# A change to a kernel

A Trainium2 kernel in raw Bass. Each change is traced through the code before it is run; then its result is given, and at the end why.

## The inputs

From the reference program:

~~~python
D_MODEL = 2048
BATCH = 1
SEQ = 256
DEPTH = 1
CHUNK = 64
N_META = 16
CONV_WIDTH = D_MODEL // 2
CONV_GROUPS = 8
CONV_KERNEL = 31
HEAD_DIM = 128
N_DELTA_HEADS = (D_MODEL // 2) // HEAD_DIM
DELTA_WIDTH = N_DELTA_HEADS * HEAD_DIM
SHORT_CONV = 4
MIX_WIDTH = CONV_WIDTH + DELTA_WIDTH
N_GROUPS = 4
EXPERTS_PER_GROUP = 8
N_EXPERTS = N_GROUPS * EXPERTS_PER_GROUP
TOP_K = 2
D_EXPERT = 512
EPS = 1e-6
IN_COLS = 2 * CONV_WIDTH + 4 * DELTA_WIDTH + 2 * N_DELTA_HEADS
kernel_name = 'hybrid_conformer_deltanet_hmoe'
_drawn_inputs = setup_inputs
def setup_inputs(seed: int = 0) -> dict:
    key = jax.random.key(seed)
    ks = jax.random.split(key, 24)
    f32 = jnp.float32
    def nrm(k, shape, scale):
        return jax.random.normal(k, shape, f32) * scale
    dt = jnp.exp(jax.random.uniform(ks[9], (DEPTH, N_DELTA_HEADS), f32, math.log(1e-3), math.log(1e-1)))
    return {
        'x': nrm(ks[0], (BATCH, SEQ, D_MODEL), 1.0),
        'meta': nrm(ks[1], (N_META, D_MODEL), 1.0),
        'attn_norm': 1.0 + nrm(ks[2], (DEPTH, D_MODEL), 0.02),
        'w_in': nrm(ks[3], (DEPTH, D_MODEL, IN_COLS), D_MODEL ** -0.5),
        'conv_dw_w': nrm(ks[4], (DEPTH, CONV_KERNEL, CONV_WIDTH), CONV_KERNEL ** -0.5),
        'conv_dw_b': nrm(ks[5], (DEPTH, CONV_WIDTH), 0.02),
        'conv_ln_g': 1.0 + nrm(ks[6], (DEPTH, CONV_WIDTH), 0.02),
        'conv_ln_b': nrm(ks[7], (DEPTH, CONV_WIDTH), 0.02),
        'short_conv_w': nrm(ks[8], (DEPTH, SHORT_CONV, 3 * DELTA_WIDTH), SHORT_CONV ** -0.5),
        'a_log': jnp.log(jax.random.uniform(ks[10], (DEPTH, N_DELTA_HEADS), f32, 1.0, 16.0)),
        'dt_bias': dt + jnp.log(-jnp.expm1(-dt)),
        'delta_norm_g': 1.0 + nrm(ks[11], (DEPTH, HEAD_DIM), 0.02),
        'w_out': nrm(ks[12], (DEPTH, MIX_WIDTH, D_MODEL), MIX_WIDTH ** -0.5),
        'ffn_norm': 1.0 + nrm(ks[13], (DEPTH, D_MODEL), 0.02),
        'w_group': nrm(ks[14], (DEPTH, D_MODEL, N_GROUPS), D_MODEL ** -0.5),
        'b_group': nrm(ks[15], (DEPTH, N_GROUPS), 0.01),
        'w_router': nrm(ks[16], (DEPTH, D_MODEL, N_EXPERTS), D_MODEL ** -0.5),
        'b_router': nrm(ks[17], (DEPTH, N_EXPERTS), 0.01),
        'w_gate': nrm(ks[18], (DEPTH, N_EXPERTS, D_MODEL, D_EXPERT), D_MODEL ** -0.5),
        'w_up': nrm(ks[19], (DEPTH, N_EXPERTS, D_MODEL, D_EXPERT), D_MODEL ** -0.5),
        'w_down': nrm(ks[20], (DEPTH, N_EXPERTS, D_EXPERT, D_MODEL), D_EXPERT ** -0.5),
        'final_norm': 1.0 + nrm(ks[21], (D_MODEL,), 0.02),
    }
def setup_inputs(seed=0):
    import zlib
    import numpy as np
    out = dict(_drawn_inputs(seed))
    spreads = {}
    factors = {'attn_norm': 3.403,
     'conv_ln_g': 12.531,
     'conv_ln_b': 24.536,
     'delta_norm_g': 3.714,
     'ffn_norm': 2.875,
     'b_group': 177.141,
     'b_router': 5.294,
     'final_norm': 21.144,
     'conv_dw_b': 3.368}
    for name, (base, spread) in spreads.items():
        noise = np.random.default_rng([zlib.crc32(name.encode()), seed]).standard_normal(out[name].shape)
        drawn = base * np.exp(spread * noise) if base else spread * noise
        out[name] = jnp.asarray(drawn.astype(out[name].dtype))
    for name, factor in factors.items():
        out[name] = (out[name] * factor).astype(out[name].dtype)
    return out
~~~

## The kernel

This version passes the check below. Parts that the changes do not touch are left out, as marked.

~~~python
from contextlib import ExitStack
import concourse.bass as bass
import numpy as np
from concourse import mybir
F32 = mybir.dt.float32
I32 = mybir.dt.int32
U32 = mybir.dt.uint32
ALU = mybir.AluOpType
ACT = mybir.ActivationFunctionType
AX = mybir.AxisListType.X
P = 128
D = 2048
KD = D // P
META = 16
SEQ = 256
# ... lines 16 to 28 left out
CAP = 64
# ... lines 30 to 33 left out
BIG = 4096
BANK = 512
PAIRS = NE // 2
HISTORY = TAPS - 1 - META
C_ID, C_UP, C_LOW, C_SUP, C_ONE, C_I64, C_I32, C_FOLD = 0, 128, 256, 384, 512, 640, 704, 736
C_END = 736 + 36
LEVELS = [1, 2, 4, 8, 16, 32, 64]
CHUNKS = [(0, META), (META, P), (META + P, P)]
GROUPS = [(c, hh) for hh in range(2) for c in range(3)]
def shape_constants():
    i, j = np.arange(P)[:, None], np.arange(P)[None, :]
    cst = np.zeros((P, C_END), np.float32)
    cst[:, C_ID:C_ID + P] = i == j
    cst[:, C_UP:C_UP + P] = i <= j
    cst[:, C_LOW:C_LOW + P] = i > j
    cst[:, C_SUP:C_SUP + P] = i < j
    cst[:, C_ONE:C_ONE + P] = 1
    cst[:, C_I64:C_I64 + CAP] = np.arange(CAP)
    cst[:, C_I32:C_I32 + NE] = np.arange(NE)
    cst[:, C_FOLD:C_FOLD + 36] = i % CAP == np.arange(36)
    masks = np.zeros((P, len(LEVELS), P), np.float32)
    for n, b in enumerate(LEVELS):
        masks[:, n] = (i // (2 * b) == j // (2 * b)) & (i // b % 2 == 1) & (j // b % 2 == 0)
    return cst, masks.reshape(P, -1)
def n_levels(c):
    return 4 if c == 0 else 7
def delta_events(engine, c):
    halves = [(f"a{v}", f"b{v}") for v in range(1, n_levels(c))]
    if engine == "pe":
        return ["turn", "decay", "lvl0"] + [x for h in halves for x in h] + ["solve", "apply"] + (["back"] if c else [])
    if engine == "act":
        return ["turn", "decay"] + (["att"] if c else []) + [h[0] for h in halves] + ["solve"] + (["norm"] if c else [])
    if engine == "dve":
        return ["turn", "decay"] + (["att"] if c else []) + ["lvl0"] + [h[1] for h in halves] + ["apply"] + \
            (["scale", "back"] if c else [])
    masks = [f"mask{v}" for v in range(n_levels(c))]
    return (["keys"] if c < 2 else []) + masks[:2] + (["scores"] if c else []) + masks[2:3] + \
        (["fade"] if c == 1 else []) + masks[3:]
def delta_counts(engine):
    at, n = {}, 0
    for g in GROUPS:
        for e in delta_events(engine, g[0]):
# ... lines 76 to 81 stand in the diff
    [("b", 4), ("a", 4), ("z", 0), ("z", 4)]
def tile_order():
    tiles, b = [], 0
    while b < len(BLOCKS):
        kind, first = BLOCKS[b]
        if kind == "b":
            tiles += [(k, first + j, b + i, j) for two in ((0, 1), (2, 3)) for i, k in enumerate("ba") for j in two]
            b += 2
        else:
            tiles += [(kind, first + j, b, j) for j in range(4)]
            b += 1
    return tiles
TILES = tile_order()
LAST_C = [max(n for n, tl in enumerate(TILES) if tl[0] == "c" and tl[1] % 8 // 4 == hh) for hh in range(2)]
C_ORDER = [tl[1] for tl in TILES if tl[0] == "c"]
TILES_THROUGH = [1 + max(n for n, tl in enumerate(TILES) if tl[2] == b) for b in range(len(BLOCKS))]
K_ORDER = list(range(8, 16)) + list(range(8))
FREED = [1 if s % 4 == 3 else len(BLOCKS) // 3 + 1 for s in range(SLOTS)]
SLOT_USES = len(BLOCKS) // 3 + 1
N_FIRST, N_ROWS, N_LATER = 7, 3, 10
PAUSE_AFTER = {"turn": 1, "apply": 1}
def step_slots():
    slots = [False] * (4 * len(TILES))
    q, half = 0, -1
    for c, hh in GROUPS:
        if hh != half:
            q, half = max(q, 4 * (LAST_C[hh] + 1) + 2), hh
        for event in delta_events("pe", c):
            if q < len(slots):
                slots[q] = True
            q += 1 + PAUSE_AFTER.get(event, 0)
    return [slots[i:i + 4] for i in range(0, len(slots), 4)]
STEP_SLOTS = step_slots()
SQUARES_AFTER = 7
WARM = 6
UT_BY_DVE, UT_BY_ACT = (0, 1, 2, 4, 6), (3, 5, 7)
GATHER_FIRST = (5, 6, 4, 7)
SCALED_BY_ACT, STORE_ORDER = (4, 5), (0, 1, 2, 3, 4, 6, 5, 7)
SCATTER_BANKS, LAST_SCATTER_BANKS = (2, 7, 5, 6), (2, 7)
TAPS_BEFORE = 11
TAPS_BETWEEN = 2
def hybrid_kernel(nc, x, meta, attn_norm, w_in, conv_dw_w, conv_dw_b, conv_ln_g, conv_ln_b, short_conv_w,
                  a_log, dt_bias, delta_norm_g, w_out, ffn_norm, w_group, b_group, w_router, b_router,
                  w_gate, w_up, w_down, final_norm, cst_in, masks_in, out):
    with ExitStack() as ctx:
# ... lines 127 to 137 left out
        masks = sb("masks", len(LEVELS) * P)
# ... lines 139 to 141 left out
        w_rt = sb("w_rt", KD * 36 + CAP - 36)
# ... lines 143 to 158 left out
        mask3 = masks[:, :].rearrange("p (l n) -> p l n", n=P)
# ... lines 160 to 171 left out
        k_tok, r_tok, scratch, decay, att, ug, x_inv, y_inv = (temp(n) for n in range(8))
        state = region_s[:, 0:1024].rearrange("p (h n) -> p h n", h=8)
        lmask = [temp(2, region_s), lmask1.rearrange("p (h n) -> p h n", h=4)]
        w_tok = lmask[1]
# ... lines 176 to 191 left out
        hidT = region_s[:, 1024:1536].rearrange("p (x k c) -> p x k c", x=2, c=CAP)
# ... lines 193 to 280 left out
        delta_pe = sem("delta_pe")
        delta_act = sem("delta_act")
        delta_dve = sem("delta_dve")
        delta_pool = sem("delta_pool")
# ... lines 285 to 337 left out
        def m4(ap):
            return ap.unsqueeze(1).to_broadcast([ap.shape[0], 4, ap.shape[1]])
        bk = [b_[:, :].rearrange("p (h n) -> p h n", h=4) for b_ in banks]
# ... lines 341 to 343 left out
        def column(i):
            c = (0, 2, 1, 3)[i % 4]
            return slice(BANK * c, BANK * (c + 1))
# ... lines 347 to 354 left out
        def read_rounds(eng):
            eng.wait_ge(plan_ready, 1)
            return eng.value_load(rounds_i[0:1, 0:1], min_val=1, max_val=SEQ // CAP)
        @block.sync
        def _(sp):
# ... lines 360 to 375 left out
            for b in range(len(BLOCKS)):
# ... lines 377 to 384 left out
                for g in range(4):
# ... lines 386 to 388 left out
                    elif b >= 3:
# ... lines 390 to 406 left out
            sp.wait_ge(delta_dve, DVE_AT[(GROUPS[-1], "back")])
# ... lines 408 to 410 left out
            def load_a(e, ahead, u, x_, again=False):
# ... lines 412 to 414 left out
                elif again:
# ... lines 416 to 485 left out
        def _(pe):
            mm, tr = nc.tensor.matmul, nc.tensor.transpose
            pe.wait_ge(warm_zeroed, 1)
            for _ in range(WARM):
                mm(banks[7], region_h[:, 0:P], region_h[:, P:P + BANK], start=True, stop=True)
# ... lines 491 to 509 left out
            def gate_products():
                pe.wait_ge(later_loaded, 16 * N_LATER)
                for k in range(KD):
                    last = mm(banks[4][0:16, 0:T], w_ba[:, 16 * k:16 * (k + 1)], uT[:, k, :], start=k == 0, stop=k == KD - 1)
# ... lines 514 to 519 left out
            def decay_sums():
                pe.wait_ge(gate_dve, 6)
                for c, (t0, m) in enumerate(CHUNKS):
                    o = 24 * c
                    mm(banks[6][0:m, o:o + 8], upper[0:m, 0:m], gdec[0:m, c, :], start=True, stop=True)
                    mm(banks[6][0:m, o + 8:o + 16], lower[0:m, 0:m], gdec[0:m, c, :], start=True, stop=True)
                    last = mm(banks[6][:, o + 16:o + 24], ones[0:m, :], gdec[0:m, c, :], start=True, stop=True)
                last.then_inc(gsum_done, 1)
            def project(n, b, j, width):
                if n >= 2:
                    pe.wait_ge((tile_read0, tile_read1)[n % 2], n // 2)
                for g in range(4):
# ... lines 532 to 539 left out
                    for k in range(4):
                        last = mm(banks[n % 2][:, 0:width], slot[s][:, 512 * k + P * j:512 * k + P * (j + 1)],
# ... lines 542 to 544 left out
                    elif j == 3:
                        last.then_inc(slot_free[s], 1)
                    yield
            def delta():
                pe.wait_ge(gexp_ready, 9)
                prev = None
                for g in GROUPS:
                    c, hh = g
                    t0, m = CHUNKS[c]
                    heads = [(j, 4 * hh + j) for j in range(4)]
                    pe.wait_ge(silu_done, QKV // 2 * (hh + 1))
                    q_, k_, v_ = (lambda h, o=o: raw[:, o + h, SHORT - 1 + t0:SHORT - 1 + t0 + m] for o in (0, 8, 16))
                    if prev:
                        pe.wait_ge(delta_dve, DVE_AT[(prev, delta_events("dve", prev[0])[-1])])
                        pe.wait_ge(delta_act, ACT_AT[(prev, delta_events("act", prev[0])[-1])])
                    for j, h in heads:
                        tr(bk[2][0:m, j, :], k_(h), ident)
                        tr(bk[3][0:m, j, :], v_(h), ident)
                        if c:
                            tr(bk[4][0:m, j, :], q_(h), ident)
                        last = mm(bk[5][0:m, j, 0:m], k_(h), k_(h), start=True, stop=True)
                    last.then_inc(delta_pe, 1)
                    yield
                    pe.wait_ge(delta_dve, DVE_AT[(g, "turn")])
                    pe.wait_ge(delta_act, ACT_AT[(g, "turn")])
                    for j, h in heads:
                        last = mm(bk[6][0:m, j, 0:m], ug[0:m, j, 0:m], lower[0:m, 0:m], start=True, stop=True)
                    if c:
                        mm(banks[7][0:m, :], lower[0:m, 0:m], ug[0:m, :, 0:m], start=True, stop=True)
                        for j, h in heads:
                            last = mm(bk[2][0:m, j, 0:m], k_(h), q_(h), start=True, stop=True)
                    last.then_inc(delta_pe, 1)
                    yield
                    pe.wait_ge(delta_pool, POOL_AT[(g, "mask0")])
                    for j, h in heads:
                        last = tr(bk[3][0:m, j, 0:m], lmask[0][0:m, j, 0:m], ident[0:m, 0:m])
                    if c:
                        pe.wait_ge(delta_dve, DVE_AT[(g, "att")])
                        for j, h in heads:
                            mm(bk[5][:, j, :], k_(h), state[:, h, :], start=True, stop=True)
                            last = mm(bk[2][:, j, :], q_(h), state[:, h, :], start=True, stop=True)
                    last.then_inc(delta_pe, 1)
                    yield
                    for v in range(1, n_levels(c)):
# ... lines 589 to 604 stand in the diff
                    for j, h in heads:
                        last = mm(bk[7][0:m, j, :], y_inv[0:m, j, 0:m], r_tok[0:m, j, :], start=True, stop=True)
                    last.then_inc(delta_pe, 1)
                    yield
                    pe.wait_ge(delta_act, ACT_AT[(g, "solve")])
                    pe.wait_ge(delta_pool, POOL_AT[(g, "scores" if c else "keys")])
                    for j, h in heads:
                        if c < 2:
                            last = mm(bk[6][:, j, :], k_tok[0:m, j, :], w_tok[0:m, j, :], start=True, stop=True)
                        if c:
                            last = mm(bk[4][:, j, :], att[0:m, j, 0:m], w_tok[0:m, j, :], start=True, stop=True)
                    last.then_inc(delta_pe, 1)
                    yield
                    if c:
                        pe.wait_ge(delta_dve, DVE_AT[(g, "scale")])
                        for j, h in heads:
                            last = tr(bk[3][:, j, :], o_tok[:, j, :], ident)
                        last.then_inc(delta_pe, 1)
                        yield
                    prev = g
            steps = delta()
            for n, (kind, _, b, j) in enumerate(TILES):
                for quarter, _ in enumerate(project(n, b, j, SEQ if kind == "z" else T)):
                    if STEP_SLOTS[n][quarter]:
                        next(steps, None)
                if n == 2:
                    turn_rows()
                if n == 10:
                    gate_products()
                if n == 11:
                    gate_turns()
                if n == 14:
                    decay_sums()
            for _ in steps:
                pass
            def project_out(t, chunks, quarters=range(4)):
                for n_k in chunks:
                    if n_k < SLOTS:
                        pe.wait_ge(slot_full[n_k], 16 * SLOT_USES)
                    else:
                        pe.wait_ge(extra_full[n_k - SLOTS], 16)
                    k = K_ORDER[n_k]
                    if k < 8 and t == 0 and k % 2 == 0:
                        pe.wait_ge(mix_done, k // 2 + 1)
                    for q in quarters:
                        last = mm(banks[4 * t + q], mixT[:, k, P * t:P * (t + 1)], w_slots[n_k][:, BANK * q:BANK * (q + 1)],
# ... lines 651 to 664 left out
            def router_product(t, g):
# ... lines 666 to 671 left out
                for k in range(4):
                    n, side = 4 * g + k, CAP * (k % 2)
                    last = mm(banks[2][side:side + CAP, P * t:P * (t + 1)], w_rt[:, 36 * n:36 * n + CAP], uTf[g % 2][:, k, :],
                              start=n < 2, stop=n >= KD - 2)
                last.then_inc(logit_part, 1)
            def router_logits(t):
                pe.wait_ge(logits_copied, t + 1)
                mm(logits_tok[t], lgT[:, P * t:P * (t + 1)], fold, start=True, stop=True).then_inc(logits_turned, 1)
# ... lines 680 to 691 left out
            pe.wait_ge(delta_dve, DVE_AT[(GROUPS[-1], "back")])
            for _ in project_out(0, range(4), (2, 3)):
                pass
            for i in range(4):
                pe.wait_ge(conv_tap, 2 * TAPS * (i + 1))
                mm(banks[4 + i], ones, mixT[:, 2 * i:2 * i + 2, :], start=True, stop=True).then_inc(ln_pe, 1)
            for _ in project_out(0, range(4, SQUARES_AFTER)):
                pass
            for i in range(4):
                pe.wait_ge(ln_act, i + 1)
                mm(banks[4 + i], ones, ln_sq[i], start=True, stop=True).then_inc(ln_pe, 1)
# ... lines 703 to 718 left out
            mm(ranks[:, 0:NE], supper, oh1[:, 0, :], start=True, stop=True)
            mm(ranks[:, NE:2 * NE], ones, oh1[:, 0, :], start=True, stop=False).then_inc(ranks_done, 1)
# ... lines 721 to 731 left out
            def first_gather(t, g):
                for k in range(4):
                    c0 = P * (4 * g + k)
                    last = mm(banks[GATHER_FIRST[g]][:, P * k:P * (k + 1)], un[:, t, c0:c0 + P], sel_g[:, t, :],
# ... lines 736 to 744 left out
            mm(ranks[:, NE:2 * NE], supper, oh1[:, 1, :], start=False, stop=True).then_inc(ranks_done, 1)
# ... lines 746 to 750 left out
            mm(ranks[:, 2 * NE:], ones, oh1[:, 0, :], start=True, stop=False)
            mm(ranks[:, 2 * NE:], ones, oh1[:, 1, :], start=False, stop=True).then_inc(totals_done, 1)
            def gather(p):
                pe.wait_ge(sel_ready, p + 1)
                for g in range(4):
                    pe.wait_ge(gather_read, 4 * p + g - 1)
                    for k in range(4):
                        c0 = P * (4 * g + k)
                        for t in range(TT):
                            last = mm(banks[5 + g % 2][:, P * k:P * (k + 1)], un[:, t, c0:c0 + P], sel_g[:, t, :],
# ... lines 761 to 770 left out
            def gate_up(p, x_, after_first=None, after_second=None):
# ... lines 772 to 774 left out
                for g in range(4):
# ... lines 776 to 779 left out
                    elif g == (1 if isinstance(u, int) and u == 2 else 0):
# ... lines 781 to 784 left out
                    for k in range(4):
                        k0 = 512 * (4 * (g % 2) + k)
                        for v in range(2):
                            last = mm(banks[x_][CAP * v:CAP * (v + 1), :], uTe[:, 4 * g + k, CAP * x_:CAP * (x_ + 1)],
# ... lines 789 to 799 left out
            def turn_hidden(u):
                for f in range(KF):
                    last = tr(banks[2][:, CAP * f:CAP * (f + 1)], hid_f[CAP:P, f, :], ident[CAP:P, CAP:P])
                last.then_inc(hid_turned, 1)
            def down_part(w, x_, n_f, f, q):
                for v in range(2):
                    c0 = 2048 * (f % 2) + 1024 * v + BANK * q
                    last = mm(banks[3 + q][CAP * v:CAP * (v + 1), :], hidT[:, x_, f, :],
# ... lines 808 to 834 left out
            def scatter(p, sb=SCATTER_BANKS):
                pe.wait_ge(selw_ready, p + 1)
                pe.wait_ge(y_dve, 2 * p + 2)
                for i in range(8):
# ... lines 839 to 842 left out
                    mm(banks[sb[i % len(sb)]], sel_wT[:, P * (i // 4):P * (i // 4 + 1)],
# ... lines 844 to 882 left out
        def _(act):
# ... lines 884 to 909 left out
            for i in UT_BY_ACT:
                t, g = i // 4, i % 4
                act.wait_ge(x_turned, 2 + i)
                for k in range(4):
                    last = act_fn(uT[:, 4 * g + k, META + P * t:META + P * (t + 1)], bk[1 + i % 5][:, k, :], ACT.Copy,
                                  scale=g_attn[:, 4 * g + k:4 * g + k + 1])
                last.then_inc(ut_act, 1)
            def take_raw(n, i):
# ... lines 918 to 920 left out
                act_fn(raw[:, C_ORDER[i], SHORT - 1:], banks[n % 2][:, 0:T], ACT.Copy).then_inc(
# ... lines 922 to 924 left out
                act_fn(raw[:, C_ORDER[i], SHORT - 1:], conv_acc[:, T * (i % 2):T * (i % 2 + 1)], ACT.Silu
                       ).then_inc(silu_done, 1)
            def gate_logits():
                act.wait_ge(gate_dve, 2)
                act_fn(tb[:, :, :], ta[:, :, :], ACT.Exp, scale=-1.0).then_inc(gate_act, 1)
                act_fn(beta[:, :, :], ba_tok[:, :, 0:NH], ACT.Exp, scale=-1.0).then_inc(gate_act, 1)
                act.wait_ge(later_loaded, 16 * N_LATER)
                act_fn(ea, alog_b[:, :], ACT.Exp).then_inc(gate_act, 1)
                act.wait_ge(gate_act, 1)
                act_fn(ta[:, :, :], tb[:, :, :], ACT.Ln, bias=1.0).then_inc(gate_act, 1)
            def decays():
                act.wait_ge(gsum_done, 1)
                for c, (_, m) in enumerate(CHUNKS):
                    for at, n_ in ((0, m), (8, m), (16, P)):
                        act_fn(egs[0:n_, c, at:at + 8], banks[6][0:n_, 24 * c + at:24 * c + at + 8], ACT.Exp
                               ).then_inc(gexp_ready, 1)
            def delta():
                for g in GROUPS:
                    c, hh = g
                    t0, m = CHUNKS[c]
                    act.wait_ge(delta_pe, PE_AT[(g, "turn")])
                    act_fn(k_tok[0:m], bk[2][0:m], ACT.Copy)
                    act_fn(r_tok[0:m], bk[3][0:m], ACT.Copy)
                    last = act_fn(scratch[0:m], bk[2][0:m], ACT.Square)
                    if c:
                        last = act_fn(x_inv[0:m], bk[4][0:m], ACT.Square)
                    last.then_inc(delta_act, 1)
                    yield
                    act.wait_ge(delta_dve, DVE_AT[(g, "turn")])
                    own.then(act_fn(lnt[0:m], kk[0:m], ACT.Ln, bias=EPS))
                    if c:
                        own.then(act_fn(lnq[0:m], qq[0:m], ACT.Ln, bias=EPS))
                    own.settle()
                    own.then(act_fn(rk[0:m], lnt[0:m], ACT.Exp, scale=-0.5))
                    if c:
                        own.then(act_fn(rq[0:m], lnq[0:m], ACT.Exp, scale=-0.5))
                        own.then(act_fn(rq2[0:m], lnq[0:m], ACT.Exp, scale=-1.0))
                    act.wait_ge(delta_pe, PE_AT[(g, "decay")])
                    act_fn(decay[0:m, :, 0:m], bk[6][0:m, :, 0:m], ACT.Exp).then_inc(delta_act, 1)
                    if c:
                        act_fn(att[0:m, :, 0:m], bk[7][0:m, :, 0:m], ACT.Exp).then_inc(delta_act, 1)
                    yield
# ... lines 967 to 973 stand in the diff
                    act_fn(w_tok[0:m], bk[7][0:m], ACT.Copy).then_inc(delta_act, 1)
                    yield
                    if c:
                        act.wait_ge(delta_dve, DVE_AT[(g, "apply")])
                        own.then(act_fn(lnt[0:m], oo[0:m], ACT.Ln, bias=EPS))
                        own.settle()
                        act_fn(ro[0:m], lnt[0:m], ACT.Exp, scale=-0.5).then_inc(delta_act, 1)
                    yield
                    if c:
                        yield
            def gate(n, kind, m):
                act.wait_ge(tile_done, n + 1)
                if m >= 2:
                    act.wait_ge(gated, m - 1)
                width = SEQ if kind == "z" else T
                return act_fn(gate_e[:, T * (m % 2):T * (m % 2) + width], banks[n % 2][:, 0:width], ACT.Exp, scale=-1.0)
            steps = delta()
            i_c = m_gate = 0
            for n, (kind, j, _, _) in enumerate(TILES):
                for _ in range(sum(STEP_SLOTS[n])):
                    next(steps, None)
                if kind == "c":
                    take_raw(n, i_c)
                    if i_c % (QKV // 2) > 0:
                        silu_raw(i_c - 1)
                    if n in LAST_C:
                        silu_raw(i_c)
                    if i_c % (QKV // 2) > 0:
                        ln_exp_table()
                    i_c += 1
                elif kind == "z":
                    gate(n, kind, m_gate).then_inc(gate_exp, 1)
                    m_gate += 1
                elif kind == "b":
                    gate(n, kind, m_gate).then_inc((tile_read0, tile_read1)[n % 2], 1)
                    m_gate += 1
                if n == 12:
                    gate_logits()
                if n == 15:
                    decays()
            for _ in steps:
                pass
# ... lines 1016 to 1028 left out
            for t in range(TT):
                for q in range(4):
                    act.wait_ge(h_ready, 4 * t + q + 1)
                    v = slice(BANK * q, BANK * (q + 1))
                    own.then(act_fn(un[:, t, v], h_res[:, t, v], ACT.Square, accum_out=ssp[:, q:q + 1]))
                own.settle()
                own.then(act_fn(ssq4, ssp, ACT.Copy, accum_out=ssh[:, t:t + 1]))
# ... lines 1036 to 1039 left out
                def normalise(g):
                    act_fn(un[:, t, BANK * g:BANK * (g + 1)].rearrange("p (k q) -> p k q", k=4),
                           h_res[:, t, :].rearrange("p (q k) -> p k q", k=KD)[:, 4 * g:4 * g + 4, :], ACT.Copy,
# ... lines 1043 to 1045 left out
                act_fn(lgT[:, P * t:P * (t + 1)], banks[2][:, P * t:P * (t + 1)], ACT.Copy).then_inc(logits_copied, 1)
# ... lines 1047 to 1053 left out
            def silu(u, x_):
# ... lines 1055 to 1057 left out
                act_fn(hs[CAP:P, :], banks[x_][0:CAP, :], ACT.Silu).then_inc(silu_gate, 1)
            def take_hidden(u, x_):
                act.wait_ge(hid_turned, u + 1)
                act_fn(hidT[:, x_], banks[2][:, 0:KF * CAP].rearrange("p (k n) -> p k n", k=KF), ACT.Copy
                       ).then_inc(hidt_ready, 1)
            def take_weights(p):
                act.wait_ge(selw_turned, p + 1)
                act_fn(sel_wT, banks[7][:, 0:SEQ], ACT.Copy).then_inc(selw_ready, 1)
            def take_y(u, x_):
                act.wait_ge(down_done, u + 1)
                for v in range(2):
                    c0 = 1024 * v + BANK
                    last = act_fn(ypair[CAP * x_:CAP * (x_ + 1), c0:c0 + BANK], banks[4][CAP * v:CAP * (v + 1), :], ACT.Copy)
# ... lines 1071 to 1096 left out
            first_added = act.value_load(rounds_i[0:1, 1:2], min_val=8 * PAIRS - 7, max_val=8 * PAIRS * (SEQ // CAP) - 7)
            for t in range(TT):
# ... lines 1099 to 1103 left out
                own.then(act_fn(ssq4, ssp, ACT.Copy, accum_out=ssh[:, t:t + 1]))
# ... lines 1105 to 1109 left out
            for n, i in enumerate(SCALED_BY_ACT):
                act.wait_ge(fin_multiplied, n + 1)
                v = column(i)
                act_fn(un[:, 1, v], un[:, 1, v], ACT.Copy, scale=rsh[:, 1:2]).then_inc(fin_scaled, 1)
        @block.vector
        def _(dve):
            tt, ts, stt = dve.tensor_tensor, dve.tensor_scalar, dve.scalar_tensor_tensor
# ... lines 1117 to 1132 left out
            def take_x(i):
                t, g = i // 4, i % 4
                dve.wait_ge(x_turned, 2 + i)
                tt(uT[:, 4 * g:4 * g + 4, META + P * t:META + P * (t + 1)], bk[1 + i % 5], b4(g_attn[:, 4 * g:4 * g + 4]), ALU.mult
# ... lines 1137 to 1140 left out
            tt(uT[:, :, 0:META], banks[6][:, 0:KD * META].rearrange("p (k n) -> p k n", n=META),
# ... lines 1142 to 1152 left out
            def gates():
# ... lines 1154 to 1159 left out
                tt(tb[:, :, :], ba_tok[:, :, NH:], dtb3, ALU.add).then_inc(gate_dve, 1)
# ... lines 1161 to 1164 left out
                tt(gdec[:, :, :], gdec[:, :, :], ta[:, :, :], ALU.add).then_inc(gate_dve, 1)
# ... lines 1166 to 1179 left out
                    ins = stt(out=acc, in0=raw[:, ch, j:j + T], scalar=short_w[:, j, ch:ch + 1], in1=acc,
                              op0=ALU.mult, op1=ALU.add)
                    if j < SHORT - 1:
                        step(ins)
                    else:
                        ins.then_inc(short_done, 1)
            def delta():
                dve.wait_ge(gexp_ready, 9)
                for g in GROUPS:
                    c, hh = g
                    t0, m = CHUNKS[c]
                    hs4 = slice(4 * hh, 4 * hh + 4)
                    e_up = egs[0:m, c, hs4]
                    dve.wait_ge(delta_pe, PE_AT[(g, "turn")])
                    tt(ug[0:m, :, 0:m], m4(upper[0:m, 0:m]), b4(gdec[0:m, c, hs4], m), ALU.mult)
                    dve.wait_ge(delta_act, ACT_AT[(g, "turn")])
                    last = dve.tensor_reduce(kk[0:m], scratch[0:m], AX, ALU.add)
                    if c:
                        last = dve.tensor_reduce(qq[0:m], x_inv[0:m], AX, ALU.add)
                    last.then_inc(delta_dve, 1)
                    yield
                    dve.wait_ge(delta_act, ACT_AT[(g, "decay")])
                    own.then(tt(decay[0:m, :, 0:m], decay[0:m, :, 0:m], bk[5][0:m, :, 0:m], ALU.mult))
                    own.then(tt(coef_b[0:m], beta[0:m, c, hs4], rk[0:m], ALU.mult))
                    if c:
                        tt(coef_a[0:m], e_up, rk[0:m], ALU.mult)
                    own.settle()
                    step(tt(coef_s[0:m], coef_b[0:m], rk[0:m], ALU.mult))
                    tt(decay[0:m, :, 0:m], decay[0:m, :, 0:m], b4(coef_s[0:m], m), ALU.mult).then_inc(delta_dve, 1)
                    if c:
                        dve.wait_ge(delta_act, ACT_AT[(g, "att")])
                        tt(att[0:m, :, 0:m], att[0:m, :, 0:m], bk[2][0:m, :, 0:m], ALU.mult).then_inc(delta_dve, 1)
                    yield
                    dve.wait_ge(delta_pe, PE_AT[(g, "lvl0")])
                    tt(y_inv[0:m, :, 0:m], m4(ident[0:m, 0:m]), bk[3][0:m, :, 0:m], ALU.subtract)
                    tt(x_inv[0:m, :, 0:m], m4(ident[0:m, 0:m]), lmask[0][0:m, :, 0:m], ALU.subtract)
                    if c:
                        step(tt(scratch[0:m], bk[5][0:m], b4(coef_a[0:m]), ALU.mult))
                        own.then(tt(r_tok[0:m], r_tok[0:m], scratch[0:m], ALU.subtract))
                        tt(o_tok[0:m], bk[2][0:m], b4(e_up), ALU.mult)
                        own.settle()
                    tt(r_tok[0:m], r_tok[0:m], b4(coef_b[0:m]), ALU.mult).then_inc(delta_dve, 1)
                    yield
# ... lines 1223 to 1232 stand in the diff
                    if c:
                        step(tt(o_tok, o_tok, bk[4], ALU.add))
                        step(tt(scratch, o_tok, o_tok, ALU.mult))
                        step(dve.tensor_reduce(oo, scratch, AX, ALU.add))
                        ins = stt(out=oo, in0=oo, scalar=1.0 / HD ** 2, in1=rq2, op0=ALU.mult, op1=ALU.mult)
                        if c == 2:
                            ins.then_inc(delta_dve, 1)
                        else:
                            dve.wait_ge(delta_pool, POOL_AT[(g, "fade")])
                            tt(state[:, hs4], state[:, hs4], bk[6], ALU.add).then_inc(delta_dve, 1)
                        dve.wait_ge(delta_act, ACT_AT[(g, "norm")])
                        step(stt(out=coef_o, in0=ro, scalar=HD ** -0.5, in1=rq, op0=ALU.mult, op1=ALU.mult))
                        tt(o_tok, o_tok, b4(coef_o), ALU.mult).then_inc(delta_dve, 1)
                        yield
                        dve.wait_ge(delta_pe, PE_AT[(g, "back")])
                        n_z = min(max(n_silu_z - 4 * hh, 0), 4)
                        z4 = mixT[:, 8 + 4 * hh:12 + 4 * hh, t0 - META:t0 - META + P]
                        if n_z:
                            last = stt(out=z4[:, 0:n_z], in0=bk[3][:, 0:n_z], scalar=g_delta, in1=z4[:, 0:n_z],
                                       op0=ALU.mult, op1=ALU.mult)
                        if n_z < 4:
                            last = ts(z4[:, n_z:], bk[3][:, n_z:], g_delta, None, ALU.mult)
                        last.then_inc(delta_dve, 1)
                        back_done.add(g)
                        yield
                    else:
                        dve.tensor_copy(state[:, hs4], bk[6]).then_inc(delta_dve, 1)
                        yield
            def conv():
                for j0 in range(0, 8, 2):
                    for tap in range(TAPS):
                        for j in (j0, j0 + 1):
                            yield j
                            acc = mixT[:, j, :]
                            if tap:
                                dve.wait_ge(conv_tap, TAPS * j0 + 2 * (tap - 1) + j - j0 + 1)
                            stt(out=acc, in0=glu[:, j, tap:tap + SEQ], scalar=dw_w[:, tap, j:j + 1],
                                in1=acc if tap else cols[:, 33 + j:34 + j].to_broadcast([P, SEQ]),
                                op0=ALU.mult, op1=ALU.add).then_inc(conv_tap, 1)
                yield 8
            n_gated = n_silu_z = 0
            back_done = set()
# ... lines 1275 to 1282 left out
            def gate(n, kind, j, m):
# ... lines 1284 to 1293 left out
                if kind == "a":
                    step(tt(glu[:, j, HISTORY:], banks[n % 2][:, 0:T], e, ALU.mult))
                    n_gated = j + 1
                else:
                    step(tt(e, banks[n % 2][:, 0:SEQ], e, ALU.mult))
                    for c in (1, 2):
                        v, ec = mixT[:, 8 + j, P * (c - 1):P * c], e[:, P * (c - 1):P * c]
                        g = (c, j // 4)
                        if g in back_done:
                            dve.wait_ge(delta_dve, DVE_AT[(g, "back")])
                            own.then(tt(v, v, ec, ALU.mult))
# ... lines 1305 to 1312 left out
            for n, (kind, j, _, _) in enumerate(TILES):
# ... lines 1314 to 1325 left out
                elif kind in "az":
# ... lines 1327 to 1341 left out
            for i in range(4):
                pr = mixT[:, 2 * i:2 * i + 2, :]
                dve.wait_ge(ln_act, 5 + i)
                step(tt(pr, pr, ln_sq[i], ALU.mult))
# ... lines 1346 to 1352 left out
            def choose(t):
# ... lines 1354 to 1366 left out
                step(tt(e_g, l_g, gneg[:, t, :].unsqueeze(2).to_broadcast([P, NG, EPG]), ALU.add))
# ... lines 1368 to 1373 left out
            def exponents(t):
                ts(ngm[:, t:t + 1], gm8[:, t, 0:1], -1.0, None, ALU.mult).then_inc(route_first, 1)
                tt(dv[:, t:t + 1], ev[:, t, 1:2], ev[:, t, 0:1], ALU.subtract).then_inc(route_second, 1)
            def weights(t):
# ... lines 1378 to 1380 left out
                step(tt(w1t, w1t, pg[:, t:t + 1], ALU.mult))
                step(dve.reciprocal(w1t, w1t))
                step(tt(w2t, w1t, ex[:, t:t + 1], ALU.mult))
# ... lines 1384 to 1386 left out
                step(tt(comb3[:, t, 0:NE], comb3[:, t, 0:NE], oh2[:, t, :], ALU.add))
# ... lines 1388 to 1392 left out
            i64 = cst[:, C_I64:C_I64 + CAP]
            def select_gather(t, e):
                for x_ in range(2):
                    last = ts(sel_g[:, t, CAP * x_:CAP * (x_ + 1)], i64, rank3[:, t, bass.ds(e + x_, 1)], None, ALU.is_equal)
                return last
            def select_weights(t, e):
                for x_ in range(2):
                    last = ts(sel_w[:, t, CAP * x_:CAP * (x_ + 1)], i64, rank3[:, t, bass.ds(e + x_, 1)],
                              comb3[:, t, bass.ds(e + x_, 1)], ALU.is_equal, ALU.mult)
                return last
            def add_out(t, q):
                dve.wait_ge(out_done, 4 * t + q + 1)
                v = h_res[:, t, BANK * q:BANK * (q + 1)]
                tt(v, v, banks[4 * t + q][:, :], ALU.add).then_inc(h_ready, 1)
            def take_turned(t, g):
# ... lines 1408 to 1411 left out
                tt(uTf[g % 2], bk[g % 2], b4(g_ffn[:, 4 * g:4 * g + 4]), ALU.mult).then_inc(utf_ready, 1)
# ... lines 1413 to 1437 left out
            def plan():
                dve.wait_ge(totals_done, 1)
                step(dve.tensor_reduce(cmx, ranks[:, 2 * NE:], AX, ALU.max))
                for i in range(1, SEQ // CAP):
                    own.then(ts(rnd[:, i - 1:i], cmx, float(i * CAP), None, ALU.is_gt))
# ... lines 1443 to 1453 left out
            def take_gathered(p):
                for g in range(4):
                    dve.wait_ge(gather_done, 4 * p + g + 1)
                    tt(uTe[:, 4 * g:4 * g + 4, :], bk[GATHER_FIRST[g] if isinstance(p, int) and p == 0 else 5 + g % 2], b4(g_ffn_pm[:, 4 * g:4 * g + 4]), ALU.mult
                       ).then_inc(gather_read, 1)
            def gated_hidden(u, x_):
# ... lines 1460 to 1462 left out
                tt(hid[CAP:P, :], hs[CAP:P, :], banks[x_][CAP:P, :], ALU.mult).then_inc(hid_ready, 1)
            def take_y(u, x_, last_of=None):
# ... lines 1465 to 1468 left out
                for v in range(2):
                    c0 = 1024 * v
                    last = dve.tensor_copy(ypair[CAP * x_:CAP * (x_ + 1), c0:c0 + BANK], banks[3][CAP * v:CAP * (v + 1), :])
                last.then_inc(y_dve, 1)
            def add_block(i, sb):
                v = h_res[:, i // 4, column(i)]
                tt(v, v, banks[sb[i % len(sb)]][:, :], ALU.add).then_inc(scatter_read, 1)
# ... lines 1476 to 1491 left out
            def one_round(r):
                if not isinstance(r, int):
                    add_scattered(r * PAIRS - 1, LAST_SCATTER_BANKS)
                    dve.wait_ge(selw_turned, r * PAIRS)
                    nxt = ts(rank3[:, :, 0:NE], rank3[:, :, 0:NE], -float(CAP), None, ALU.add)
# ... lines 1497 to 1516 left out
                ins.then_inc(fin_dve, 1)
            first_added = dve.value_load(rounds_i[0:1, 1:2], min_val=8 * PAIRS - 7, max_val=8 * PAIRS * (SEQ // CAP) - 7)
            for i in range(8):
                dve.wait_ge(scatter_done, first_added + i)
                add_block(i, LAST_SCATTER_BANKS)
                if i == 5:
                    dve.wait_ge(fin_act, 1)
                    dve.wait_ge(fin_loaded, 16)
                    scaled(0, 0)
            for q in range(1, 4):
                scaled(0, q)
            dve.wait_ge(fin_act, 2)
            for q in (2, 3):
                scaled(1, q)
        @block.gpsimd
        def _(pool):
            pool.memset(region_h[:, 0:P + BANK], 0.0).then_inc(warm_zeroed, 1)
            pool.memset(glu[:, :, 0:HISTORY], 0.0).then_inc(zeroed, 1)
            pool.memset(ba_tok[:, :, :], 0.0).then_inc(zeroed, 1)
            pool.memset(w_rt[:, KD * 36:], 0.0).then_inc(zeroed, 1)
            pool.wait_ge(x_turned, 2 * 4 + 1)
            pool.memset(raw[:, :, 0:SHORT - 1], 0.0).then_inc(zeroed, 1)
            def delta():
                for g in GROUPS:
                    c, hh = g
                    m = CHUNKS[c][1]
                    hs4 = slice(4 * hh, 4 * hh + 4)
                    for event in delta_events("pool", c):
                        if event == "keys":
                            pool.wait_ge(delta_act, ACT_AT[(g, "turn")])
                            args = (k_tok[0:m], k_tok[0:m], b4(egs[0:m, c, 8 + 4 * hh:12 + 4 * hh]))
                        elif event == "scores":
                            pool.wait_ge(delta_dve, DVE_AT[(g, "att")])
                            args = (att[0:m], att[0:m], m4(upper[0:m, 0:m]))
                        elif event == "fade":
                            args = (state[:, hs4], state[:, hs4], b4(egs[:, c, 16 + 4 * hh:20 + 4 * hh]))
                        else:
                            v = int(event[4:])
                            if v == 0:
                                pool.wait_ge(delta_dve, DVE_AT[(g, "decay")])
                            elif v == 2:
                                pool.wait_ge(delta_dve, DVE_AT[(g, "lvl0")])
# ... lines 1559 to 1565 stand in the diff
            pool.wait_ge(gexp_ready, 9)
            for _ in delta():
                pass
            read_rounds(pool)
            first_added = pool.value_load(rounds_i[0:1, 1:2], min_val=8 * PAIRS - 7, max_val=8 * PAIRS * (SEQ // CAP) - 7)
            pool.wait_ge(fin_loaded, 16)
            for i in SCALED_BY_ACT:
                pool.wait_ge(scatter_read, first_added + i)
                v = column(i)
                pool.tensor_tensor(un[:, 1, v], h_res[:, 1, v], fin_b[:, v], ALU.mult).then_inc(fin_multiplied, 1)
_INS = ["x", "meta", "attn_norm", "w_in", "conv_dw_w", "conv_dw_b", "conv_ln_g", "conv_ln_b", "short_conv_w",
        "a_log", "dt_bias", "delta_norm_g", "w_out", "ffn_norm", "w_group", "b_group", "w_router", "b_router",
        "w_gate", "w_up", "w_down", "final_norm"]
def kernel(**inputs):
    import numpy as _np
    import concourse.bacc as _bacc
    from concourse import mybir as _mybir
    from concourse.bass_utils import run_bass_kernel_spmd as _run
    nc = _bacc.Bacc("TRN2", target_bir_lowering=False, num_devices=1)
    arrays, args = {}, []
    named = [(n, _np.ascontiguousarray(inputs[n])) for n in _INS]
    named += list(zip(("cst_in", "masks_in"), shape_constants()))
    for name, a in named:
        arrays[f"in_{name}_dram"] = a
        args.append(nc.dram_tensor(f"in_{name}_dram", a.shape, _mybir.dt.from_np(a.dtype), kind="ExternalInput").ap())
    args.append(nc.dram_tensor("out_0_dram", (1, SEQ, D), F32, kind="ExternalOutput").ap())
    hybrid_kernel(nc, *args)
    r = _run(nc, [arrays], core_ids=[0])
    return r.results[0]["out_0_dram"]
~~~

## The check

Each version is built for the chip and then run in the instruction-level simulator with its race detector on. The run must end, and the outputs must be finite and agree with the reference within bounds. A version can fail by a data race, a semaphore race, a deadlock, NaN or inf, wrong values, a read of memory that it has not written, or a refusal by the build. The simulator fills memory that was never written with NaN and refuses most reads of bytes that still belong to an earlier tile.

## Change 1, to the kernel above

~~~diff
--- before.py
+++ after.py
@@ -76,6 +76,9 @@
             n += 1
             at[(g, e)] = n
     return at
+HALVES = (slice(0, CAP), slice(CAP, P))
+A_BANKS, Y_BANKS, X_BANKS = (3, 5), (4, 2), (6, 7)
+JOIN = len(LEVELS) - 1
 PE_AT, ACT_AT, DVE_AT, POOL_AT = (delta_counts(e) for e in ("pe", "act", "dve", "pool"))
 FIRST_COLUMN = {"a": 0, "b": CW, "c": 2 * CW, "z": 2 * CW + QKV * P}
 BLOCKS = [("b", 0), ("a", 0)] + [("c", o + 4 * hh) for hh in range(2) for o in (8, 16, 0)] + \
@@ -589,16 +592,33 @@
                         pe.wait_ge(delta_pool, POOL_AT[(g, f"mask{v}")])
                         pe.wait_ge(delta_dve, DVE_AT[(g, "lvl0" if v == 1 else f"b{v - 1}")])
                         for j, h in heads:
-                            last = mm(bk[3][0:m, j, 0:m], lmask[v % 2][0:m, j, 0:m], y_inv[0:m, j, 0:m],
-                                      start=True, stop=True)
+                            if c == 0:
+                                last = mm(bk[3][0:m, j, 0:m], lmask[v % 2][0:m, j, 0:m], y_inv[0:m, j, 0:m],
+                                          start=True, stop=True)
+                            elif v == JOIN:
+                                last = mm(bk[3][0:CAP, j, CAP:P], lmask[v % 2][CAP:P, j, 0:CAP], y_inv[CAP:P, j, CAP:P],
+                                          start=True, stop=True)
+                            else:
+                                for b_, lo in zip(A_BANKS, HALVES):
+                                    last = mm(bk[b_][lo, j, lo], lmask[v % 2][lo, j, lo], y_inv[lo, j, lo],
+                                              start=True, stop=True)
                         last.then_inc(delta_pe, 1)
                         yield
                         pe.wait_ge(delta_act, ACT_AT[(g, f"a{v}")])
                         for j, h in heads:
-                            last = mm(bk[4][0:m, j, 0:m], x_inv[0:m, j, 0:m], scratch[0:m, j, 0:m], start=True, stop=True)
-                            if v < n_levels(c) - 1:
-                                last = mm(bk[6][0:m, j, 0:m], scratch[0:m, j, 0:m], x_inv[0:m, j, 0:m],
+                            if c == 0:
+                                last = mm(bk[4][0:m, j, 0:m], x_inv[0:m, j, 0:m], scratch[0:m, j, 0:m], start=True, stop=True)
+                                if v < n_levels(c) - 1:
+                                    last = mm(bk[6][0:m, j, 0:m], scratch[0:m, j, 0:m], x_inv[0:m, j, 0:m],
+                                              start=True, stop=True)
+                            elif v == JOIN:
+                                last = mm(bk[4][0:CAP, j, CAP:P], x_inv[0:CAP, j, 0:CAP], scratch[0:CAP, j, CAP:P],
                                           start=True, stop=True)
+                            else:
+                                for b_, lo in zip(Y_BANKS, HALVES):
+                                    last = mm(bk[b_][lo, j, lo], x_inv[lo, j, lo], scratch[lo, j, lo], start=True, stop=True)
+                                for b_, lo in zip(X_BANKS, HALVES[:1 if v == JOIN - 1 else 2]):
+                                    last = mm(bk[b_][lo, j, lo], scratch[lo, j, lo], x_inv[lo, j, lo], start=True, stop=True)
                         last.then_inc(delta_pe, 1)
                         yield
                     pe.wait_ge(delta_dve, DVE_AT[(g, f"b{n_levels(c) - 1}")])
@@ -967,7 +987,14 @@
                     yield
                     for v in range(1, n_levels(c)):
                         act.wait_ge(delta_pe, PE_AT[(g, f"a{v}")])
-                        act_fn(scratch[0:m, :, 0:m], bk[3][0:m, :, 0:m], ACT.Copy).then_inc(delta_act, 1)
+                        if c == 0:
+                            last = act_fn(scratch[0:m, :, 0:m], bk[3][0:m, :, 0:m], ACT.Copy)
+                        elif v == JOIN:
+                            last = act_fn(scratch[0:CAP, :, CAP:P], bk[3][0:CAP, :, CAP:P], ACT.Copy)
+                        else:
+                            for b_, lo in zip(A_BANKS, HALVES):
+                                last = act_fn(scratch[lo, :, lo], bk[b_][lo, :, lo], ACT.Copy)
+                        last.then_inc(delta_act, 1)
                         yield
                         yield
                     act.wait_ge(delta_pe, PE_AT[(g, "solve")])
@@ -1223,10 +1250,18 @@
                     for v in range(1, n_levels(c)):
                         yield
                         dve.wait_ge(delta_pe, PE_AT[(g, f"b{v}")])
-                        if v < n_levels(c) - 1:
-                            tt(x_inv[0:m, :, 0:m], x_inv[0:m, :, 0:m], bk[6][0:m, :, 0:m], ALU.subtract)
-                        tt(y_inv[0:m, :, 0:m], y_inv[0:m, :, 0:m], bk[4][0:m, :, 0:m], ALU.subtract
-                           ).then_inc(delta_dve, 1)
+                        if c == 0:
+                            if v < n_levels(c) - 1:
+                                tt(x_inv[0:m, :, 0:m], x_inv[0:m, :, 0:m], bk[6][0:m, :, 0:m], ALU.subtract)
+                            last = tt(y_inv[0:m, :, 0:m], y_inv[0:m, :, 0:m], bk[4][0:m, :, 0:m], ALU.subtract)
+                        elif v == JOIN:
+                            last = tt(y_inv[0:CAP, :, CAP:P], y_inv[0:CAP, :, CAP:P], bk[4][0:CAP, :, CAP:P], ALU.subtract)
+                        else:
+                            for b_, lo in zip(X_BANKS, HALVES[:1 if v == JOIN - 1 else 2]):
+                                tt(x_inv[lo, :, lo], x_inv[lo, :, lo], bk[b_][lo, :, lo], ALU.subtract)
+                            for b_, lo in zip(Y_BANKS, HALVES):
+                                last = tt(y_inv[lo, :, lo], y_inv[lo, :, lo], bk[b_][lo, :, lo], ALU.subtract)
+                        last.then_inc(delta_dve, 1)
                         yield
                     yield
                     dve.wait_ge(delta_pe, PE_AT[(g, "apply")])
@@ -1559,7 +1594,10 @@
                                 pool.wait_ge(delta_pe, PE_AT[(g, "lvl0")])
                             elif v > 2:
                                 pool.wait_ge(delta_pe, PE_AT[(g, f"a{v - 2}")])
-                            args = (lmask[v % 2][0:m, :, 0:m], decay[0:m, :, 0:m], m4(mask3[0:m, v, 0:m]))
+                            if v == JOIN:
+                                args = (lmask[v % 2][0:m, :, 0:CAP], decay[0:m, :, 0:CAP], m4(mask3[0:m, v, 0:CAP]))
+                            else:
+                                args = (lmask[v % 2][0:m, :, 0:m], decay[0:m, :, 0:m], m4(mask3[0:m, v, 0:m]))
                         pool.tensor_tensor(*args, ALU.mult).then_inc(delta_pool, 1)
                         yield
             pool.wait_ge(later_loaded, 16 * N_LATER)
~~~

### Trace

1. The hunks, in order.
 - Module constants: `HALVES` = (0:64, 64:128), `A_BANKS` = (3, 5), `Y_BANKS` = (4, 2), `X_BANKS` = (6, 7), `JOIN` = 6.
 - PE `delta`: the "a" and "b" products of levels 1 to 5 become two 64x64 products per head for c > 0. Level 6 becomes one off-diagonal product. Banks 2 to 7, operands `lmask`, `y_inv`, `x_inv`, `scratch`.
 - ACT: the copy into `scratch` is split by half (banks 3 and 5), with an off-diagonal form at level 6.
 - DVE: the subtractions are split by half (banks 6, 7, 4, 2), with an off-diagonal form at level 6.
 - Pool: the level-6 mask product covers columns 0:64 only.

2. Names and counts. `LEVELS`, `CAP` = 64 and `P` are defined above the inserted lines, and `len(LEVELS) - 1` is 6. With c = 0, `n_levels` is 4, so v runs 1 to 3 and never meets `JOIN`; m = 16 takes the old forms. With c > 0, v runs 1 to 6. Each event still has one `last.then_inc(...)` and every branch sets `last`. On PE at v = 5, `HALVES[:1]` gives one X product, and DVE has the same expression. The yields are unchanged, and `PE_AT`, `ACT_AT`, `DVE_AT` and `POOL_AT` remain right.

3. Is the block split exact? The mask of level v demands `i // (2b) == j // (2b)`. For v = 1, b = 2 the blocks are 4 wide; for v = 5, b = 32 they are 64 wide. All these masks are zero across the two halves. Level 0 writes `y_inv` and `x_inv` as identity minus a masked matrix with 2-wide blocks, over the full tile, so cross-half elements are zeros. Two 64x64 products therefore equal the old diagonal blocks, and the cross blocks stay zero.

4. Is level 6 exact? Its mask has b = 64: rows 64:128, columns 0:64. The old "a" product is the transpose of `lmask` times `y_inv`; only output rows 0:64 are nonzero, contracting over 64:128. `y_inv` is upper triangular, so only its columns 64:128 contribute. The new operands are `lmask[..][CAP:P, j, 0:CAP]` and `y_inv[CAP:P, j, CAP:P]`, output `bk[3][0:CAP, j, CAP:P]`: exactly that block. The old "b" product then needs `x_inv[0:64, 0:64]`, because the product's rows 64:128 were zero and the upper block of `x_inv` is zero. The new line reads those. The result goes to `y_inv[0:CAP, :, CAP:P]`, the only block that changes.

5. Is skipping the second X half at v = 5 safe? The level-5 Y product for half 1 reads `x_inv[64:128, :, 64:128]` as left by level 4. Level 6 reads only `x_inv[0:64, :, 0:64]`, which X bank 6 updates at level 5. "solve" reads `y_inv` alone. Nothing printed later reads the stale half before the next group's square overwrites it.

6. Shapes and start partitions. A half-1 product has K = 64 from partition 64, M = 64 into PSUM partitions 64:128, N = 64. Level 6 has K from 64 and output from 0, with both operands starting at 64. The Trainium skill's tensor engine page gives the row from the operands' start and the column from the output's start, at 0/32/64/96, so both are legal. DVE's halved `tt` has one SBUF and one PSUM input, which meets the one-PSUM-input limit and cannot be the two-SBUF-input hang case.

7. Can two row tiles write one bank at once? The PSUM page says different row tiles must not share a bank concurrently. In "a" half 0 goes to bank 3 and half 1 to bank 5; in "b" they go to 4 and 2, then 6 and 7. The pairs are disjoint. At level 6, row tile 64 writes bank 3, last written by row tile 0 at a5; between them PE waits for DVE `b5`, which waits for PE b5, itself issued after the wait for ACT a5. Closed.

8. Bank 5 gains a writer at a1. The earlier contents are `k_(h)` times `state`, read by DVE in `step(tt(scratch[0:m], bk[5][0:m], ...))` before the "lvl0" increment. PE waits on "lvl0" for v = 1 before writing. DVE's earlier "decay" read of bank 5 also precedes that increment. Closed.

9. Bank 2 gains a writer at b1. DVE's last reads are in `att` and in `tt(o_tok[0:m], bk[2][0:m], ...)`, both issued before the "lvl0" increment on the same strictly FIFO queue, with `own.settle()` and the final multiply after them. ACT's reads of bank 2 are from "turn". The a1 wait precedes b1 in PE's program, so the write follows.

10. Bank 7 gains a writer at b1. ACT reads it for `att` and then increments. DVE `att` waits for that increment, and PE waits for DVE `att` at the level-0 stage. "solve" later overwrites bank 7 after the wait on `b6`; DVE's last read there is at b4. Closed.

11. A middle trip, v = 3, c = 1. PE waits for mask3 and DVE b2, writes banks 3 and 5. ACT waits for a3, copies both halves, and only the second copy increments. PE then writes 4, 2, 6 and 7. DVE waits for b3 and subtracts four times, the last incrementing. No engine reads a bank while PE writes it: during b3 ACT has finished, and during a4 DVE b3 has finished. `scratch` for a4 is written by ACT after PE a4, which follows b3's products, so the old reads are done.

12. Does any half read unwritten bytes? `scratch[lo, :, lo]` is copied in the same level, and level 6 reads only 0:64 by 64:128, just copied. PSUM reads match what PE wrote: bank 3 [0:64, 64:128] at a6, bank 4 the same at b6. `y_inv` was written in full at level 0.

13. Pool's level 6: `lmask[0][0:128, :, 0:64]`, `decay` and the broadcast mask are all [128, 4, 64]. It waits for PE a4, the last reader of `lmask[0]`. PE reads only columns 0:64, rows 64:128. `lmask[1]` is `w_tok`, written by ACT after "solve", after a5's read. Closed.

14. Next uses. "apply" writes banks 6 and 4 after ACT "solve"; the next group's "turn" writes 2 to 5 after the previous group's final DVE and ACT events, beyond all new reads. `project` uses banks 0 and 1. The bodies of `turn_rows` and `gate_turns` are left out; they are issued at tiles 2 and 11, while `delta` needs `gexp_ready` at 9 from decays issued after tile 14.

15. The riskiest new access is PE's write of banks 2, 5 and 7 in the early levels; the "lvl0" wait at v = 1 orders it after every earlier reader. The algebra holds block by block. The forecast is a pass, with residual risk in details not printed.

Verdict before the run: it passes the check (chance of passing: 91 in 100).

### Result

The version passed the check. It also gave the right result on a Trainium2 chip.

## Why change 1 passed

A near version failed with a data race:

~~~text
RaceCondition: Serialization hazard (Pool instruction with Q7 core 4 reading SBUF partitions 64-79 then Pool instruction with Q7 core 0 reading SBUF partitions 64-79): the earlier instruction is Pool instruction #24 and engine Pool is only synchronized with Pool instructions through #23 when the current instruction issues; two Q7 cores both reading, or both writing, the same 16 SBUF partitions at the same time can corrupt data and hang the Pool engine (seen on trn2 hardware). Make the Pool engine wait for the earlier instruction's completion before it issues the current one.
Earlier instruction:
[cut]
~~~

From that version to this one:

~~~diff
--- before.py
+++ after.py
@@ -1596,5 +1596,5 @@
                                 pool.wait_ge(delta_pe, PE_AT[(g, f"a{v - 2}")])
                             if v == JOIN:
-                                args = (lmask[v % 2][CAP:P, :, 0:CAP], decay[CAP:P, :, 0:CAP], m4(mask3[CAP:P, v, 0:CAP]))
+                                args = (lmask[v % 2][0:m, :, 0:CAP], decay[0:m, :, 0:CAP], m4(mask3[0:m, v, 0:CAP]))
                             else:
                                 args = (lmask[v % 2][0:m, :, 0:m], decay[0:m, :, 0:m], m4(mask3[0:m, v, 0:m]))
~~~

The place that could most easily have broken is Pool's level-6 mask product. Only rows 64:128 of columns 0:64 are needed, but the line keeps all rows: `args = (lmask[v % 2][0:m, :, 0:CAP], decay[0:m, :, 0:CAP], m4(mask3[0:m, v, 0:CAP]))`. Every operand then starts at partition 0, as in the neighbouring mask products, so the same Q7 core serves the same 16 partitions throughout.

The near version began these operands at `CAP`. Cores are counted from the operand's start, so core 0 then served partitions 64-79, which core 4 served in an instruction starting at 0. The message names that pair: core 4 reading 64-79, then core 0, with Pool synchronized only through #23 while the earlier instruction is #24. The earlier one is likely `mask5`: both read `decay`, and the wait on `a4` proves only `mask4` finished, because PE's a4 products wait for `mask4`. The rule comes from the message; the GPSIMD page supplies that consecutive Pool instructions are no barrier between cores.

The tensor side holds because the level 1 to 5 masks do not cross the halves and the two row tiles of each product group use different banks: (3, 5), (4, 2), (6, 7).

The trace in hindsight. Step 13 reached the deciding line and gave its full-height shapes, but closed only the data order. It never asked which Q7 core serves which partitions, so the main Pool hazard was closed by luck. Steps 3 and 4 justify the values, steps 7 to 10 the banks.

Step 5 is false in "before the next group's square overwrites it": after group (2, 0) comes (0, 1), where c = 0 runs no square into `x_inv`; the stale half is simply unread. Step 6, "Level 6 has K from 64", holds for the first product; the second starts at 0.

Step 14 named left-out bodies, `turn_rows` and `gate_turns`; the simulator pass settles that doubt for the checker. Step 15's ordering holds, but it called PE's writes of banks 2, 5 and 7 the riskiest new access, and the near version broke on Pool's mask product instead.

To carry over. When a Pool instruction is trimmed to part of its partitions, check whether its operands still start where its neighbours' do, because the Q7 cores are counted from that start; otherwise look for a wait on the earlier Pool instruction.
